# A change to a kernel

A Trainium2 kernel in raw Bass. Each change is traced through the code before it is run; then its result is given, and at the end why.

## The inputs

From the reference program:

~~~python
D_MODEL = 2048
BATCH = 1
SEQ = 256
DEPTH = 1
N_MEM = 256
EPS = 1e-6
CONV_WIDTH = D_MODEL
CONV_K = 31
GLA_HEADS = 4
GLA_DK = D_MODEL // 2
GLA_DV = D_MODEL
GLA_DKH = GLA_DK // GLA_HEADS
GLA_DVH = GLA_DV // GLA_HEADS
GLA_RANK = 16
GLA_TAU = 16.0
CHUNK = 64
MEM_HEADS = 4
MEM_HD = 128
MEM_WIDTH = MEM_HEADS * MEM_HD
N_BRANCH = 3
SPLIT_SIZES = [
    CONV_WIDTH,
    CONV_WIDTH,
    CONV_WIDTH,
    GLA_DK,
    GLA_DK,
    GLA_DV,
    GLA_DV,
    GLA_RANK,
    MEM_WIDTH,
    MEM_WIDTH,
    N_BRANCH * D_MODEL,
]
SPLITS = [int(s) for s in np.cumsum(SPLIT_SIZES)[:-1]]
D_IN = int(sum(SPLIT_SIZES))
_first_inputs = first_inputs
_narrow_inputs = first_inputs
N_HEADS = 16
HEAD_DIM = 128
N_KV_HEADS = 4
KV_REP = N_HEADS // N_KV_HEADS
D_ATTN = N_HEADS * HEAD_DIM
D_KV = N_KV_HEADS * HEAD_DIM
IDX_HEADS = 8
IDX_DIM = 64
TOPK_MAX = 256
Q_BLOCK = 128
SGU_CHUNK = 128
SGU_GROUPS = 16
D_SGU = D_MODEL
SGU_GROUP_DIM = D_SGU // SGU_GROUPS
D_FF = 4 * D_MODEL
def setup_inputs(seed=0):
    out = dict(first_inputs(seed))
    for name, value in second_inputs(seed + 1).items():
        if name != "x":
            out[name + "_2"] = value
    for name, value in third_inputs(seed + 2).items():
        if name != "x":
            out[name + "_3"] = value
    return out
def setup_inputs(seed=0):
    import zlib
    import numpy as np
    out = dict(_drawn_inputs(seed))
    spreads = {}
    factors = {}
    for name, (base, spread) in spreads.items():
        noise = np.random.default_rng([zlib.crc32(name.encode()), seed]).standard_normal(out[name].shape)
        drawn = base * np.exp(spread * noise) if base else spread * noise
        out[name] = __import__('jax').numpy.asarray(drawn.astype(out[name].dtype))
    for name, factor in factors.items():
        out[name] = (out[name] * factor).astype(out[name].dtype)
    return out
~~~

## The kernel

This version passes the check below. Parts that the changes do not touch are left out, as marked.

~~~python
from contextlib import ExitStack
import numpy as np
import concourse.bass as bass
from concourse import mybir
F32 = mybir.dt.float32
F32R = mybir.dt.float32r
ACT = mybir.ActivationFunctionType
ALU = mybir.AluOpType
AX = mybir.AxisListType
P = 128
T = 256
TT = T // P
# ... lines 13 to 16 left out
MEM_HEADS = 4
# ... lines 18 to 54 left out
class Stage:
    unit = 0
# ... lines 57 to 65 left out
def build(nc, ins, out, blocks):
    plan = stream_plan(blocks)
    units = [(name, u, kc, cols) for name, n, kc, cols in plan for u in range(n)]
    with ExitStack() as ctx:
# ... lines 70 to 98 left out
        quarters_done = sem("quarters_done")
# ... lines 100 to 109 left out
        st = Stage()
        st.gains, st.split_by = [], {}
        flow = []
        tables_at = -(-nc.sbuf_base // 32) * 32
        class Tables:
            def __init__(s):
                s.at = tables_at
# ... lines 117 to 119 left out
        class stage:
            def __init__(s):
                s.programs = {}
# ... lines 123 to 165 left out
        def prefetch(sp, g0, n):
            g, end = g0 + 2, min(g0 + n + 2, len(units))
            while g < end:
# ... lines 169 to 172 left out
                if pairs >= 2:
                    u0 = units[g][1]
                    with sp.Fori(0, pairs, 1) as i:
                        for j in range(2):
                            for h in range(2):
                                sp.wait_ge(quarters_done, 8 * i + (4 * (g + j) + 2 * h - 6))
# ... lines 179 to 181 left out
                for _ in range(run):
                    for h in range(2):
                        sp.wait_ge(quarters_done, 4 * g + 2 * h - 6)
# ... lines 185 to 200 left out
        def unit_work(eng, quarter, g0, i2, j, epilogue, split, late):
# ... lines 202 to 207 left out
            if not late:
# ... lines 209 to 211 left out
            if late:
                epilogue(i2, j)
            split(i2, j)
        def all_units(eng, quarter, g0, n, epilogue, split, late):
            other = g0 + n >= len(units) or units[g0 + n][2:] != units[g0][2:]
            looped = n - 2 if other else n
            if looped >= 4:
                assert n % 2 == 0
                with eng.Fori(0, looped // 2, 1) as i:
                    for j in range(2):
                        unit_work(eng, quarter, g0, 2 * i, j, epilogue, split, late)
            else:
                looped = 0
            for u in range(looped, n):
                unit_work(eng, quarter, g0, u - u % 2, u % 2, epilogue, split, late)
        def pe_body(pe, g0, rhs, natural, fresh=None):
# ... lines 228 to 230 left out
            def body(i2, j, quarters=range(4)):
# ... lines 232 to 234 left out
                for q in quarters:
# ... lines 236 to 257 left out
                    sweep([(wlo, r_hi)], False, True).then_inc(quarters_done, 1)
# ... lines 259 to 263 left out
        class Prod:
            def __init__(s, name, rhs, kind, dst=None, src=None, bias=None, scale=1.0, natural=False, at=0, after=False, rows=P, step=2, split=None, needs_loads=False, sums=None, also=None, before=None, gain=None, feeds=None, groups=None):
                s.g0 = st.unit
                assert units[s.g0][:2] == (name, 0), (units[s.g0], name)
                s.n = [x[1] for x in plan if x[0] == name][0]
                st.unit += s.n
                s.rhs, s.kind, s.dst, s.src, s.bias, s.scale, s.natural, s.at = rhs, kind, dst, src, bias, scale, natural, at
                s.after, s.rows, s.step = after, rows, step
                s.before = before
                s.also = also
                s.feeds = feeds
                s.written = None
                s.late = units[s.g0][2] < DC
                s.gain = gain
                s.split, s.needs_loads = split, needs_loads
                s.act0, s.mid0 = st.gated, st.mids
                s.split0 = st.splits
                s.fresh = by_quarter(*st.split_by[after if type(after) is str else "last"]) if after else None
                if feeds and len(feeds[2]) == 2:
                    st.gains.append(feeds[2])
                if split or feeds:
                    st.splits += s.n
                    st.split_by[name] = st.split_by["last"] = (st.splits, groups or s.n)
                s.sums, s.sq0, s.added0 = sums, norm_base[0], st.added
                if sums is not None:
                    st.added += s.n + 1
                    norm_base[0] += s.n
                    norm_base[1] += 1
                if kind not in ACT_ONLY + DVE_ONLY:
                    st.gated += s.n
                if kind in ("silu_mul", "gate_add", "mul_add", "relu2"):
                    st.mids += s.n
# ... lines 296 to 338 left out
            def act(s, act):
                all_units(act, round_weights, s.g0, s.n, lambda i2, j: s.act_epilogue(act, i2, j), lambda i2, j: s.act_split(act, i2, j), s.late)
# ... lines 341 to 344 left out
            def part(s, quarter, epilogue, eng, u, part):
                g = s.g0 + u
                if part == 3 and not s.late:
# ... lines 348 to 352 left out
                if part == 3 and s.late:
# ... lines 354 to 398 left out
            def act_epilogue(s, act, i2, j):
# ... lines 400 to 402 left out
                act.wait_ge(quarters_done, 4 * i2 + (4 * (s.g0 + j) + 4))
# ... lines 404 to 418 left out
                    for c in range(2):
                        o = s.dst[:, bass.ds(2 * i2 + (2 * j + c + s.at), 1), :].rearrange("p a t -> p (a t)")
                        a = nc.scalar.activation(o, ps[:, c, :], ACT.Sigmoid if s.kind == "sig" else ACT.Identity,
                                                 bias=vec(s.bias[0], 2 * i2 + (2 * j + c + s.bias[1])) if s.bias else 0.0)
                    a.then_inc(bank_free, 1)
                    return
                if s.also is not None:
                    nc.scalar.activation(s.chunks(s.also, i2, j), s.chunks(s.also, i2, j), ACT.Sigmoid)
                act.wait_ge(bank_free, i2 + (s.g0 + j + 1))
                if s.kind in ("gate_set", "gate_add") and s.bias:
                    for c in range(2):
                        a = nc.scalar.activation(tmp[slot][:, c, :], ps[:, c, :], ACT.Sigmoid,
                                                 bias=vec(s.bias[0], 2 * i2 + (2 * j + c + s.bias[1])))
                else:
                    f = {"sig_mul": ACT.Sigmoid, "silu": ACT.Sigmoid, "silu_mul": ACT.Sigmoid, "gate_set": ACT.Sigmoid, "gate_add": ACT.Sigmoid, "relu2": ACT.Relu}[s.kind]
                    a = nc.scalar.activation(tmp[slot][:, :, :], ps, f)
                a.then_inc(act_ready, 1)
            def dve(s, dve):
                if s.feeds and len(s.feeds[2]) == 2:
                    g, h = (vecs[:, VEC_AT[x]:VEC_AT[x] + DC] for x in s.feeds[2])
                    nc.vector.tensor_tensor(small[:, 0:DC], g, h, ALU.mult).then_inc(gains_in, 1)
                    dve.wait_ge(gains_in, st.gains.index(s.feeds[2]) + 1)
                if s.sums is not None:
                    if s.gain:
                        g = vecs[:, VEC_AT[s.gain]:VEC_AT[s.gain] + DC]
                        nc.vector.tensor_tensor(small[:, 40:40 + DC], g, g, ALU.mult)
                        nc.vector.memset(stat[:, 2:4, :], 0.0)
                    nc.vector.memset(stat[:, 0:2, :], 0.0).then_inc(squares_added, 1)
                if s.kind not in ACT_ONLY:
                    dve.wait_ge(bank_free, s.g0 + 2)
                all_units(dve, rest_of_weights, s.g0, s.n, lambda i2, j: s.dve_epilogue(dve, i2, j), lambda i2, j: s.dve_split(dve, i2, j), s.late)
            def dve_epilogue(s, dve, i2, j):
                if s.kind in ACT_ONLY:
                    return
                slot, ps, d = s.views(i2, j)
                dve.wait_ge(bank_free, i2 + (s.g0 + j + 2))
                if s.kind == "scaled":
                    dve.wait_ge(quarters_done, 4 * i2 + (4 * (s.g0 + j) + 4))
                    nc.vector.scalar_tensor_tensor(out=d, in0=ps, scalar=s.scale, in1=by_token(2), op0=ALU.mult, op1=ALU.mult).then_inc(bank_free, 1)
                    return
                if s.kind == "resid":
                    dve.wait_ge(quarters_done, 4 * i2 + (4 * (s.g0 + j) + 4))
                    nc.vector.tensor_tensor(d, ps, d, ALU.add).then_inc(bank_free, 1)
                    return
                if s.kind == "bias_mul":
                    dve.wait_ge(quarters_done, 4 * i2 + (4 * (s.g0 + j) + 4))
                    for c in range(2):
                        o = s.dst[:, bass.ds(2 * i2 + (2 * j + c), 1), :].rearrange("p a t -> p (a t)")
                        a = nc.vector.scalar_tensor_tensor(out=o, in0=ps[:, c, :], scalar=vec(s.bias, 2 * i2 + (2 * j + c)) if s.bias else 0.0,
                                                           in1=o, op0=ALU.add, op1=ALU.mult)
                    a.then_inc(bank_free, 1)
                    return
                if s.kind == "mul_add":
                    dve.wait_ge(quarters_done, 4 * i2 + (4 * (s.g0 + j) + 4))
                    nc.vector.tensor_tensor(tmp2[slot][:, :, :], ps, s.src[:, bass.ds(2 * i2 + (2 * j + s.at), 2), :], ALU.mult).then_inc(dve_mid, 1)
                    dve.wait_ge(dve_mid, i2 + (s.mid0 + j + 1))
                    nc.vector.tensor_tensor(d, tmp2[slot][:, :, :], d, ALU.add).then_inc(bank_free, 1)
                    return
                if s.written:
                    dve.wait_ge(s.written, 2 * (i2 + j) + 2)
                dve.wait_ge(act_ready, i2 + (s.act0 + j + 1))
                t = tmp[slot][:, :, :]
                if s.kind == "sig_mul":
                    last = nc.vector.tensor_tensor(d, t, d, ALU.mult)
                elif s.kind == "silu":
                    last = nc.vector.tensor_tensor(d, ps, t, ALU.mult)
                elif s.kind == "relu2":
                    nc.vector.tensor_tensor(tmp2[slot][:, :, :], t, t, ALU.mult).then_inc(dve_mid, 1)
                    dve.wait_ge(dve_mid, i2 + (s.mid0 + j + 1))
                    last = nc.vector.tensor_tensor(d, tmp2[slot][:, :, :], by_token(2), ALU.mult)
                elif s.kind == "gate_set":
                    last = nc.vector.tensor_tensor(d, t, s.src[:, bass.ds(2 * i2 + 2 * j, 2), :], ALU.mult)
                else:
                    if s.kind == "silu_mul":
                        a = nc.vector.tensor_tensor(tmp2[slot][:, :, :], ps, t, ALU.mult)
                    else:
                        a = nc.vector.tensor_tensor(tmp2[slot][:, :, :], t, s.src[:, bass.ds(2 * i2 + 2 * j, 2), :], ALU.mult)
                    a.then_inc(dve_mid, 1)
                    dve.wait_ge(dve_mid, i2 + (s.mid0 + j + 1))
                    last = nc.vector.tensor_tensor(d, tmp2[slot][:, :, :], d,
# ... lines 499 to 513 stand in the diff
                    p.sp(sp)
                if late:
                    sp.wait_ge(*s.loads_after)
                for src, dst in s.loads:
                    sp.dma_start(dst, ins[src] if type(src) is str else src).then_inc(s.loaded, 16)
                for p in s.prods[late:]:
                    p.sp(sp)
                if s.loads:
                    sp.wait_ge(s.loaded, 16 * len(s.loads))
            def pe(s, pe):
                if s.ahead:
                    s.ahead[0].pe_unit(pe, s.ahead[1])
                for p in s.prods:
                    p.pe(pe)
            def act(s, act):
                if s.pre:
                    s.pre.act(act)
                if s.ahead:
                    s.ahead[0].act_unit(act, s.ahead[1])
                for p in s.prods:
                    p.act(act)
            def dve(s, dve):
                if s.pre:
                    s.pre.dve(dve)
                if s.dve_pre:
                    s.dve_pre(dve)
                if s.ahead:
                    s.ahead[0].dve_unit(dve, s.ahead[1])
                if s.dve_body:
                    s.dve_body(dve, s.prods)
                    return
                for p in s.prods:
                    if p.needs_loads:
                        dve.wait_ge(s.loaded, 16 * len(s.loads))
                    if p.before:
                        dve.wait_ge(bank_free, p.g0 + 2)
                        p.before(dve)
                    p.dve(dve)
        def products(*args, **kw):
            run = Run(*args, **kw)
            with stage() as block:
                @block.sync
                def _(sp):
                    run.sp(sp)
                @block.tensor
                def _(pe):
                    run.pe(pe)
                @block.scalar
                def _(act):
                    run.act(act)
                @block.vector
                def _(dve):
                    run.dve(dve)
            return run
        class Split:
            def __init__(s, groups, make, raw, hi, lo):
                s.groups, s.make, s.raw, s.hi, s.lo = groups, make, raw, hi, lo
                s.made0, s.split0 = st.made, st.splits
                st.made += groups
                st.splits += groups
                st.split_by["last"] = (st.splits, groups)
            def act(s, act):
                for q in range(s.groups):
                    act.wait_ge(split_in, s.made0 + q + 1)
                    nc.scalar.activation(s.hi(q), s.raw(q), ACT.Copy).then_inc(split_hi, 1)
            def dve(s, dve):
                s.make(dve, 0).then_inc(split_in, 1)
                for q in range(s.groups):
                    if q + 1 < s.groups:
                        s.make(dve, q + 1).then_inc(split_in, 1)
                    dve.wait_ge(split_hi, s.split0 + q + 1)
                    nc.vector.tensor_tensor(s.lo(q), s.raw(q), s.hi(q).bitcast(F32), ALU.subtract).then_inc(split_done, 1)
        def G(*a, **k):
            return (a, k)
        nstage = [0]
        def stage_sems(*names):
            nstage[0] += 1
            return [sem(f"s{nstage[0]}_{n}") for n in names]
        def linker(eng, chain):
            count = [0]
            def link(x):
                count[0] += 1
                x.then_inc(chain, 1)
                eng.wait_ge(chain, count[0])
            return link
# ... lines 599 to 744 left out
        def first_product(lead, then, gain, src, split, sums, factors, opening=None, mid=None, loads=(), dve_body=None):
# ... lines 746 to 754 left out
            run = Run(*then, loads=loads, dve_body=dve_body)
# ... lines 756 to 760 left out
            with stage() as block:
                @block.sync
                def _(sp):
# ... lines 764 to 766 left out
                    if mid:
# ... lines 768 to 770 left out
                        sp.wait_ge(quarters_done, 4 * (lead.g0 + lead.n))
                    for src_in, dst_in in loads:
# ... lines 773 to 809 left out
                def _(dve):
# ... lines 811 to 847 left out
                    if dve_body:
                        dve_body(dve, run.prods)
# ... lines 850 to 853 left out
            return (run.loaded if loads else None), (spilled if mid else None)
        class Opening:
            def __init__(s, x, squares, split, gain):
                s.x, s.squares, s.split, s.gain = x, squares, split, gain
                s.x_in = stage_sems(*[f"x_in{q}" for q in range(4)])
                s.vecs_in, s.consts = stage_sems("vecs_in", "consts_in")
                st.splits += 4
                st.split_by["last"] = (st.splits, 4)
                norm_base[0] += 4
# ... lines 863 to 925 left out
        def attention(nh, qk, v, o, pbuf, ptbuf, mask=None, causal=False, side=(), gate=None, split=None, quarters=None, act_first=None, dve_between=None, loads=None, table=None):
            (qk_done, mx_done, exp_done, p_done, chain, tr_done, trc_done, o_done, oc_done) = stage_sems(
                "qk_done", "mx_done", "exp_done", "p_done", "dve_chain", "tr_done", "trc_done", "o_done", "oc_done")
            ready = 4 * st.unit + 2
            side = [Prod(*p[0], **p[1]) for p in side]
            quarters = quarters or 4 * sum(p.n for p in side)
            split0 = st.splits
            if gate:
                (gate_sig,) = stage_sems("gate_sig")
                st.splits += nh
                st.split_by["last"] = (st.splits, nh)
# ... lines 937 to 941 left out
            with stage() as block:
                @block.sync
                def _(sp):
                    for n, p in enumerate(side):
                        if n and loads:
                            loads(sp, qk_done)
                        p.sp(sp)
                @block.tensor
                def _(pe):
# ... lines 951 to 961 left out
                    for h in range(nh):
# ... lines 963 to 975 left out
                        if h:
                            pe.wait_ge(oc_done, h)
# ... lines 978 to 981 left out
                        mm.then_inc(o_done, 1)
                @block.vector
                def _(dve):
# ... lines 985 to 1012 left out
                    def output(h):
                        dve.wait_ge(o_done, h + 1)
                        if gate is None:
                            nc.vector.tensor_copy(o(h), psa[:, 3, 0:T]).then_inc(oc_done, 1)
                        else:
                            nc.vector.tensor_tensor(o(h), psa[:, 3, 0:T], gate[2](h), ALU.mult).then_inc(oc_done, 1)
# ... lines 1019 to 1041 left out
                def _(act):
# ... lines 1043 to 1051 left out
                    def rounded(h):
                        act.wait_ge(oc_done, h + 1)
# ... lines 1054 to 1060 left out
                    for h in range(nh):
# ... lines 1062 to 1068 left out
                        if h >= 2:
                            act.wait_ge(o_done, h - 1)
# ... lines 1071 to 1077 left out
            return side, qk_done, o_done, oc_done
        S = arena
        H = pair(1, 0)
        state = {"x": ins["x_t"]}
        def enter(gain, then, **kw):
            split = (arena_r[1], arena_r[0])
            (name, _, _), lead = then[0][0], dict(then[0][1])
            if st.unit == 0:
                opening = Opening(S[0], S[7], (arena_r[4], arena_r[8]), gain)
                first = G(name, pair(4, 8), "scaled", after=True, **lead)
                return first_product(first, then[1:], gain, S[0], split, None, lambda c: vcol(gain, c), opening=opening, **kw)
            src, gain1, feeds, sums = state["left"]
            spill = nc.dram_tensor(f"residual_{gain}", (P, DC, T), F32, kind="Internal").ap()
            state["x"] = spill
            first = G(name, pair(*feeds), "scaled", after=True, **lead)
            return first_product(first, then[1:], gain, src, split, sums, lambda c: small[:, c:c + 1], mid=(spill, S[8], gain1), **kw)
        def block_1(own):
            sb = own.sb
            masks = sb("level_masks", [P, 8, P])
            stt = sb("gla_scores", [P, 2, T])
            alpha_t, wal2 = S[4][0:16, 8, :], S[4][0:16, 12:16, :].rearrange("p c t -> p (c t)")
            U, CV = S[3], S[5]
            (conv_step,) = stage_sems("conv_step")
            K31 = 31
            def taps(dve, group, a, b):
                def ch(buf, cc, lo, hi):
                    return buf[:, bass.ds(4 * group + cc, 1), lo:hi].rearrange("p a t -> p (a t)")
                for n in range(a, b):
                    lag, cc = n // 4, n % 4
                    w = vecs[:, bass.ds(group * (4 * K31) + (VEC_AT["dw_w"] + cc * K31 + K31 - 1 - lag), 1)]
                    if lag == 0:
                        x = nc.vector.tensor_scalar(ch(CV, cc, 0, T), ch(U, cc, 0, T), w, vec("dw_b", 4 * group + cc), ALU.mult, ALU.add)
                    else:
                        dve.wait_ge(conv_step, group * (4 * K31) + (4 * (lag - 1) + cc + 1))
                        x = nc.vector.scalar_tensor_tensor(out=ch(CV, cc, lag, T), in0=ch(U, cc, 0, T - lag), scalar=w,
                                                           in1=ch(CV, cc, lag, T), op0=ALU.mult, op1=ALU.add)
                    x.then_inc(conv_step, 1)
            def first_taps(dve, prods):
                (conv_b,) = prods
                dve.wait_ge(bank_free, conv_b.g0 + 2)
                for u in range(2):
                    conv_b.dve_unit(dve, u)
                dve.wait_ge(bank_free, conv_b.g0 + 2 + 2)
                n = 4 * (conv_b.n - 2)
                for u in range(2, conv_b.n):
                    for part in range(4):
                        conv_b.dve_part(dve, u, part)
                        i = 4 * (u - 2) + part
                        taps(dve, 0, i * 4 * K31 // n, (i + 1) * 4 * K31 // n)
            def other_taps(dve, prods):
                g0, rounds = prods[0].g0, DC // 4 - 1
                dve.wait_ge(bank_free, g0 + 2)
                n = 4 * sum(p.n for p in prods) // rounds
                with dve.Fori(0, rounds, 1) as r:
                    for i in range(n):
                        rest_of_weights(dve, (n // 4) * r, g0 + (i + 2) // 4, (i + 2) % 4)
                        taps(dve, r + 1, i * 4 * K31 // n, (i + 1) * 4 * K31 // n)
            enter("ln_in_g", (G("conv_a", H, "copy", dst=U), G("conv_b", H, "sig_mul", dst=U)), dve_body=first_taps)
            QK, V = S[6], S[7]
            Vn = V[:, :, :].rearrange("p c t -> p (c t)").rearrange("p (t n) -> p t n", t=TT)
            tables = products(G("gla_q", H, "copy", dst=QK, scale=1.0 / 16, step=4), G("gla_k", H, "copy", dst=QK, at=2, step=4),
                              G("gla_v", H, "copy", dst=Vn, natural=True), G("gate0", H, "sig", dst=Y, bias=("b_gate", 0)), dve_body=other_taps,
                              loads=(("level_masks", masks[:, :, :]), ("w_alpha2", wal2)))
            quarter = lambda buf: (lambda q: buf[:, 4 * q:4 * q + 4, :])
            gated = Split(4, lambda dve, q: nc.vector.tensor_tensor(quarter(CV)(q), quarter(CV)(q), quarter(U)(q), ALU.mult),
                          quarter(CV), quarter(arena_r[8]), quarter(arena_r[5]))
            summed = stage_sems("z_done", "z_abs", "z_log", "decays_in")
            layer_norm_silu(CV, "conv_ln_g", "conv_ln_b", S[8], G("conv_z", H, "silu", dst=U), U, gated, lambda q: (conv_step, 4 * K31 * (q + 1)),
                            (G("alpha", H, "copy_small", dst=alpha_t), G("conv_out", pair(8, 5), "bias_mul", after=True, dst=Y, bias="b_conv_out")),
                            lambda alpha: log_decays(alpha, alpha_t, wal2, tables, *summed))
            o_used, top_done = gated_linear_attention(QK, Vn, masks, stt, tables, summed[3])
            O = QK
            M, MH, MQ, MV = S[4], pair(7, 4), S[6], S[5]
            gla_output(O, CV, M, o_used, top_done)
            MVn = MV[:, 0:4, :].rearrange("p c t -> p (c t)").rearrange("p (t n) -> p t n", t=TT)
            products(G("mem_q", H, "copy", dst=MQ, at=4, scale=float(128 ** -0.5)),
                     G("mem_k", MH, "copy", after=True, dst=MQ), G("mem_v", MH, "copy", dst=MVn, natural=True))
            def mem_qk(h, ps):
                for t in range(TT):
                    mm = nc.tensor.matmul(ps[:, t * T:(t + 1) * T], MQ[:, 4 + h, t * P:(t + 1) * P], MQ[:, h, :], start=True, stop=True)
                return mm
            PB = S[8][:, 0:4, :].rearrange("p (b t) s -> p b t s", b=2)
            PT = S[8][:, 4:8, :].rearrange("p (b t) s -> p b t s", b=2)
            _, _, o_done, oc_done = attention(MEM_HEADS, mem_qk, lambda h, s: MVn[:, s, h * P:(h + 1) * P], lambda h: MQ[:, 8 + h, :], PB, PT,
                                        side=(G("gate2a", H, "sig", dst=Tm, bias=("b_gate", 32)),))
            X = S[5]
            by_pairs = [g for c in range(4) for g in (
                G(f"gate2b{c}", H, "sig", dst=Tm, at=8 + 2 * c, bias=("b_gate", 40 + 2 * c)),
# ... lines 1166 to 1172 stand in the diff
            def z_pe(pe):
                pe.wait_ge(tables.loaded, 32)
                pe.wait_ge(bank_free, alpha.g0 + 3)
                for c in range(8):
                    mm = nc.tensor.matmul(psa[:, c // 2, (c % 2) * T:(c % 2 + 1) * T], wal2[:, c * P:(c + 1) * P],
                                          alpha_t, start=True, stop=True)
                mm.then_inc(z_done, 1)
            def z_act(act, n):
                if n == 11:
                    act.wait_ge(z_abs, 9)
                    nc.scalar.activation(LA[:, 0:8, :], LA[:, 0:8, :], ACT.Exp).then_inc(z_log, 1)
                if n == 13:
                    act.wait_ge(z_log, 1)
                    nc.scalar.activation(LA[:, 8:16, :], LA[:, 0:8, :], ACT.Ln, bias=1.0).then_inc(z_log, 1)
            def z_dve(dve, n):
                v = nc.vector
                if 4 <= n < 8:
                    if n == 4:
                        dve.wait_ge(z_done, 1)
                    for c in (2 * n - 8, 2 * n - 7):
                        v.tensor_scalar(B[:, c, :], psa[:, c // 2, (c % 2) * T:(c % 2 + 1) * T], vcol("b_alpha", c), None, ALU.add).then_inc(z_abs, 1)
                if n == 9:
                    dve.wait_ge(z_abs, 8)
                    v.scalar_tensor_tensor(out=LA[:, 0:8, :], in0=B[:, 0:8, :], scalar=-1.0, in1=B[:, 0:8, :], op0=ALU.mult, op1=ALU.min).then_inc(z_abs, 1)
                if n == 11:
                    dve.wait_ge(z_abs, 9)
                    v.tensor_scalar(B[:, 0:8, :], B[:, 0:8, :], 0.0, 1.0 / 16, ALU.min, ALU.mult).then_inc(z_abs, 1)
                if n == 16:
                    dve.wait_ge(z_abs, 10)
                    dve.wait_ge(z_log, 2)
                    v.scalar_tensor_tensor(out=LA[:, 0:8, :], in0=LA[:, 8:16, :], scalar=-1.0 / 16, in1=B[:, 0:8, :], op0=ALU.mult, op1=ALU.add).then_inc(z_abs, 1)
                if 18 <= n < 26:
                    c = n - 18
                    if c == 0:
                        dve.wait_ge(z_abs, 11)
                    v.tensor_tensor_scan(B[:, c, :], LA[:, c, :], LA[:, c, :], 0.0, ALU.add, ALU.bypass).then_inc(decays_in, 1)
            return z_pe, z_act, z_dve
        def gla_output(O, CV, M, o_used, top_done):
            b_sq, b_sums, b_in, b_root, _, _ = norm_base
            gla_z = Prod("gla_z", H, "silu_mul", dst=CV, split=(arena_r[8], arena_r[5]), also=Tm)
            state["gla_z"] = gla_z
            gla_out = Prod("gla_out", pair(8, 5), "mul_add", after=True, dst=Y, src=Tm)
            mem = make_split(M, M, DC, "mem_ln_g", (arena_r[7], arena_r[4]))
            mem_in, folds = stage_sems("mem_in", "squares_folded")
            squares, mem_squares = S[8], S[6]
            n = 4
            mean = psa[:, 0:2, :].rearrange("p b (k t) -> p (b k) t", k=2)
            with stage() as block:
                @block.sync
                def _(sp):
                    gla_z.sp(sp)
                    sp.wait_ge(o_used, 16)
                    sp.dma_start(M[:, :, :], ins["mem_t"]).then_inc(mem_in, 16)
                    gla_out.sp(sp)
                @block.scalar
                def _(act):
                    act.wait_ge(top_done, GLA_HEADS)
                    for h in range(GLA_HEADS):
                        act.wait_ge(o_used, 4 * h + 4)
                        nc.scalar.activation(squares[:, 4 * h:4 * h + 4, :], O[:, 4 * h:4 * h + 4, :], ACT.Square).then_inc(sq_ready, 1)
                        if h < 2:
                            gla_z.act_part(act, 0, h)
                    gla_z.act_part(act, 0, 2)
                    gla_z.act_part(act, 0, 3)
                    root(act, b_in + 1, stat[:, 0:4, :])
                    for u in range(1, gla_z.n):
                        gla_z.act_part(act, u, 0)
                        gla_z.act_part(act, u, 1)
                        gla_z.act_split(act, u - 1 - (u - 1) % 2, (u - 1) % 2)
                        gla_z.act_part(act, u, 2)
                        gla_z.act_part(act, u, 3)
                    gla_z.act_split(act, gla_z.n - 2, 1)
                    for u in range(gla_out.n):
                        for part in range(4):
                            gla_out.act_part(act, u, part)
                            if u == 1:
                                act.wait_ge(mem_in, 16)
                                nc.scalar.activation(mem_squares[:, 4 * part:4 * part + 4, :], M[:, 4 * part:4 * part + 4, :], ACT.Square).then_inc(sq_ready, 1)
                            if u == 3 and part == 0:
                                root(act, b_in + 2)
# ... lines 1253 to 1340 left out
        def gated_linear_attention(QK, Vn, masks, stt, tables, decays_in):
# ... lines 1342 to 1344 left out
            diff_ready, exp_ready, links, top_done, ops_ready, levels_done, scores_ready, o_done, o_used = stage_sems(
                "diff_ready", "exp_ready", "dve_links", "top_done", "ops_ready", "levels_done", "scores_ready", "o_done", "o_used")
# ... lines 1347 to 1351 left out
            with stage() as block:
# ... lines 1353 to 1356 left out
                def _(dve):
# ... lines 1358 to 1385 left out
                    def output(h, c):
                        dve.wait_ge(o_done, 4 * h + c + 1)
# ... lines 1388 to 1390 left out
                    dve.wait_ge(quarters_done, 4 * side.g0)
# ... lines 1392 to 1463 left out
                def _(pe):
# ... lines 1465 to 1468 left out
                    for h in range(GLA_HEADS):
# ... lines 1470 to 1494 left out
                        for c in range(4):
# ... lines 1496 to 1499 left out
                            nc.tensor.matmul(bank[:, P:T], Vn[:, 1, col:col + P], stt[:, 1, P:T], start=False, stop=True).then_inc(o_done, 1)
# ... lines 1501 to 1509 left out
        def rwkv(own):
# ... lines 1511 to 1518 left out
            tables, spilled = enter("g_pre_3", (G("rwkv_rk", H, "copy", dst=RK), G("rwkv_v", H, "copy", dst=VD),
                     G("rwkv_da", H, "copy", dst=AA, at=12, rows=96)),
                     loads=(("head_ones", blk[:, :]), ("rwkv_w2", S[7][0:96, :, :]), ("chunk_masks", masks64[:, :, :, :]),
# ... lines 1522 to 1652 left out
        def rwkv_scan(own, scan, RK, VD, LW, AA, scan_masks, stored, tables):
            sb = own.sb
            early, late = [[S[7], 0], [S[8], 0]], [[S[6], 0]]
# ... lines 1656 to 1671 left out
            for d in range(2):
# ... lines 1673 to 1684 left out
                q.M1 = carve(late, 512).rearrange("p (c k n) -> p c k n", c=NCH, k=2)
                q.M2 = carve(late, 512).rearrange("p (c k n) -> p c k n", c=NCH, k=2)
                q.SQ1 = two(carve(late, 512))
                q.B = [by(carve(late, 256)) for _ in range(2)]
# ... lines 1689 to 1708 left out
            def product(pe, u, q, piece):
# ... lines 1710 to 1712 left out
                if piece == 2:
# ... lines 1714 to 1718 left out
                    x.then_inc(quarters_done, 1)
# ... lines 1720 to 1731 left out
            def product_out(act, u):
                act.wait_ge(quarters_done, 4 * (unit0 + u) + 4)
# ... lines 1734 to 1945 left out
            with stage() as block:
# ... lines 1947 to 1999 left out
                def _(dve):
                    for it in range(NC8):
                        ahead = it + 1 < NC8
                        for n, (name, _, a) in enumerate(STEPS):
# ... lines 2004 to 2013 left out
                            if name == "gram" and ahead:
# ... lines 2015 to 2017 left out
                            if name in ("d8", "b8") and ahead:
                                keys(dve, it + 1, 0 if name == "d8" else 1)
                            if name in ("cz", "tt") and ahead:
# ... lines 2021 to 2210 left out
        def mla(own):
# ... lines 2212 to 2247 left out
            products(G("mla_q_rope", QL, "copy", after=True, dst=RO, scale=scale), G("mla_q_nope", QL, "copy", dst=QN, scale=scale),
                     G("mla_k_nope", KL, "copy", dst=QN, at=8), G("mla_v", KL, "copy", dst=VN, natural=True), dve_body=rotated, sp_first=table_in)
# ... lines 2250 to 2257 left out
            PB = S[4][:, 0:4, :].rearrange("p (b t) s -> p b t s", b=2)
            PT = S[4][:, 4:8, :].rearrange("p (b t) s -> p b t s", b=2)
            (gate_mla,), _, o_done, _ = attention(8, qk, lambda h, s: VN[:, s, h * P:(h + 1) * P], lambda h: OA[:, h, :], PB, PT,
                      side=(G("gate_mla", H, "sig", dst=S[7]),), quarters=28, split=(arena_r[2], arena_r[3]),
                      gate=([S[k][:, 8:12, :] for k in (4, 3)], [S[k][:, 12:16, :] for k in (4, 3)], lambda h: S[4 - h % 2][:, 8 + h // 2, :]))
            ending = products(G("br_mla", pair(2, 3), "mul_add", after=True, dst=S[8], src=S[7], split=(arena_r[5], arena_r[8])),
                              G("w_out_3", pair(5, 8), "copy", after=True, dst=Tm, sums=S[4]), loads=((state["x"], S[6][:, :, :]),),
                              loads_after=(o_done, 8), ahead=(gate_mla, 7))
# ... lines 2266 to 2332 left out
        def sparse_attention(own, tri):
# ... lines 2334 to 2342 left out
            tables, spilled = enter("norm1_g_2", (G("sa_q", H, "copy", dst=Q, scale=float(128 ** -0.5)), G("sa_k", H, "copy", dst=KI),
                     G("sa_v", H, "copy", dst=VN, natural=True), G("sa_qi", H, "copy", dst=KI, at=4),
                     G("sa_ki", H, "copy_small", dst=KI[0:72, 9, :])),
                     loads=(("bucket_onehot", onehot), ("rel_bias", rel[:, :]), ("exchange", exch[:, :]),
# ... lines 2347 to 2464 left out
            PB = S[8][:, 0:4, :].rearrange("p (b t) s -> p b t s", b=2)
            PT = S[8][:, 4:8, :].rearrange("p (b t) s -> p b t s", b=2)
# ... lines 2467 to 2537 left out
            def loads(sp, qk_done):
# ... lines 2539 to 2541 left out
            (_, gate_a), qk_done, o_done, oc_done = attention(
                NH, qk, lambda h, s: VN[:, s, (h // (NH // NKV)) * P:(h // (NH // NKV) + 1) * P], lambda h: Q[:, h, :], PB, PT, mask=MK, causal=True,
                side=(G("sgu_v", H, "copy_groups", natural=True, dst=VS), G("gate_a", H, "sig_mul", dst=Q)), quarters=60,
                act_first=act_first, dve_between=dve_between, loads=loads, table=(dma_b, 48))
            gate_a.written = oc_done
# ... lines 2547 to 2551 left out
            with stage() as block:
# ... lines 2553 to 2560 left out
                def _(pe):
# ... lines 2562 to 2571 left out
                    for q in range(4):
                        gate_a.pe_quarter(pe, 7, q)
                        if q == 1:
                            pe.wait_ge(oc_done, NH)
# ... lines 2576 to 2734 left out
    for d, (after, before) in enumerate(((row < col, row > col), (row > col, row < col))):
# ... lines 2736 to 2758 left out
~~~

## The check

Each version is built for the chip and then run in the instruction-level simulator with its race detector on. The run must end, and the outputs must be finite and agree with the reference within bounds. A version can fail by a data race, a semaphore race, a deadlock, NaN or inf, wrong values, a read of memory that it has not written, or a refusal by the build. The simulator fills memory that was never written with NaN and refuses most reads of bytes that still belong to an earlier tile.

## Change 1, to the kernel above

~~~diff
--- before.py
+++ after.py
@@ -499,15 +499,15 @@
                                                    ALU.mult if s.kind == "silu_mul" else ALU.add)
                 last.then_inc(bank_free, 1)
         class Run:
-            def __init__(s, *args, dve_body=None, loads=(), pre=None, dve_pre=None, loads_after=None, sp_first=None, ahead=None):
+            def __init__(s, *args, dve_body=None, loads=(), pre=None, dve_pre=None, loads_after=None, loads_at=1, sp_first=None, ahead=None):
                 s.sp_first, s.ahead = sp_first, ahead
                 s.prods = [Prod(*a[0], **a[1]) for a in args]
                 s.dve_body, s.loads, s.pre, s.dve_pre = dve_body, loads, pre, dve_pre
-                s.loads_after = loads_after
+                s.loads_after, s.loads_at = loads_after, loads_at
                 if loads:
                     (s.loaded,) = stage_sems("loaded")
             def sp(s, sp):
-                late = 1 if s.loads_after else 0
+                late = s.loads_at if s.loads_after else 0
                 if s.sp_first:
                     s.sp_first(sp)
                 for p in s.prods[:late]:
@@ -1166,7 +1166,7 @@
                 G(f"mem_out{c}", pair(8, 6, 8, 12), "mul_add", after="mem_z" if c == 0 else False, dst=Y, at=4 * c, src=Tm, split=(arena_r[4], arena_r[2]), groups=8 if c == 3 else None))]
             ending = products(G("mem_z", H, "silu_mul", dst=MQ, at=8, split=(arena_r[8], arena_r[6])), *by_pairs,
                      G("w_out", pair(4, 2), "resid", after=True, dst=X, needs_loads=True, sums=S[7], gain="final_g", feeds=(arena_r[6], arena_r[3], ("final_g", "norm1_g_2"))), loads=((state["x"], X[:, :, :]),),
-                     loads_after=(o_done, MEM_HEADS), dve_pre=lambda dve: dve.wait_ge(oc_done, MEM_HEADS))
+                     loads_after=(quarters_done, 4 * st.unit + 1), loads_at=0, dve_pre=lambda dve: dve.wait_ge(oc_done, MEM_HEADS))
             state["left"] = (X, "final_g", (6, 3), ending.prods[-1])
         def log_decays(alpha, alpha_t, wal2, tables, z_done, z_abs, z_log, decays_in):
             B, LA = S[4], S[3]
~~~

### Trace

1. The diff, in order.
 - `Run.__init__` gains `loads_at=1`, stored as `s.loads_at`.
 - `Run.sp`: `late` changes from 1 to `s.loads_at` whenever `loads_after` is set.
 - The `ending` call of `block_1`: `loads_after` changes from `(o_done, MEM_HEADS)` to `(quarters_done, 4 * st.unit + 1)`, and `loads_at=0` is added. The DMA concerned fills `X[:, :, :]`, which is `S[5]`, from `state["x"]`.

2. Value of the new threshold. The keyword is evaluated before `Run` builds its Prods, so `st.unit` is still the first unit of `mem_z`, call it g. The threshold is 4g+1: one quarter of `mem_z` unit 0 finished.

3. Could that threshold hang SP if it were waited on ahead of `mem_z`'s own weight prefetch? `prefetch` starts at `g0 + 2`, so units g and g+1 are fetched by the preceding product, `gate2a`. Its last waits for unit g+1 are `4 * g + 2 * h - 6` with that unit's number: 4(g+1)-6 = 4g-2 and 4(g+1)-4 = 4g. The first quarter of `mem_z` would not need a load behind the wait. No cycle arises there.

4. Would the threshold cover the attention's reads if waited on? PE runs the `mem_z` quarter after the attention stage's matmuls, and the Trainium skill's TensorE page states that MATMULs start and complete in program order. As a value, 4g+1 would imply that the attention matmuls have finished.

5. Is the wait emitted? Running `Run.sp` with `loads_at=0`:
 - `late = s.loads_at if s.loads_after else 0` gives 0.
 - `for p in s.prods[:late]` is empty.
 - `if late:` is false, so `sp.wait_ge(*s.loads_after)` is never issued.
 - `sp.dma_start(dst, ...)` for X follows immediately.
 - `for p in s.prods[late:]` then runs all prods, starting with `mem_z`.
 So `late` is both the position and the guard, and position 0 switches the guard off. Step 4's ordering is absent from SP's program.

6. The `mla` call keeps the default `loads_at=1`: late is 1, the first prod goes first, then `(o_done, 8)` is waited on. Calls without `loads_after` still get late 0, as earlier. Neither changes.

7. What does SP's own earlier program impose on the X load? In `attention`, SP runs only `p.sp(sp)` for `gate2a`. Its last wait, by step 3, is quarters_done >= 4g, meaning all of `gate2a`'s quarters are done. `gate2a` covers chunks 0 to 7 of Tm in pairs, so 4 units and 16 quarters, spread over 4 heads by the default `quarters`. SP waits on no `o_done` and no `oc_done` there.

8. Who still uses `S[5]` then? `MV` is `S[5]`, and `MVn` is a view of its chunks 0 to 3. The attention's `v` argument is `lambda h, s: MVn[:, s, h * P:(h + 1) * P]`, read by PE in the output matmuls that end each head with `mm.then_inc(o_done, 1)`. Before these for h=3, PE waits `oc_done` >= 3. The X load writes all 16 chunks of `S[5]`, so it covers every byte of MVn.

9. Does quarters_done >= 4g imply the h=3 output matmuls are finished? The placement of the side quarters within a head (lines 951 to 975) is left out. The output matmul is the last thing of a head's iteration, so the final quarter would have to come after the head loop to cover it. The increment of a quarter says nothing about matmuls issued later. The removed wait for `o_done` at `MEM_HEADS` was the only printed line tying this DMA to those reads.

10. Could the stage boundary order them? The body of `stage` is left out. The printed calls carry their own cross-stage waits, such as `dve_pre=lambda dve: dve.wait_ge(oc_done, MEM_HEADS)` in this very call, and prefetches run ahead into the next stage's units. That points to engines flowing through stages without a barrier.

11. The consumer side: `w_out` has `needs_loads=True`, so DVE waits `loaded` >= 16 before using X. That covers read-after-load only. The new keyword is plain Python and the DMA operands are unchanged, so no build refusal follows.

12. Weighing. No hang follows, because the omitted wait blocks nothing. The first fault is the DMA writing `S[5]` while PE may still read `MVn` for the last head or heads, with nothing printed ordering the two. Wrong attention values may follow too, but the race detector should meet the unordered pair first. The remaining doubt is the unseen stage body and the quarter placement. The forecast is a data race.

Verdict before the run: it fails with a data race (chance of passing: 8 in 100).

### Result

The version failed with a data race.

~~~text
RaceCondition: Single-core race (core 0)
WRITE(arena5) without proper synchronization with prior op READ(arena5) which is PE instruction #8957, but this WRITE is only synchronized with PE instructions through #8956. The current op is SDMA packets on HWDGE queue of SP (qSPDynamicHW) engines 0,1,2,3,4,5,6,7,8,9,10,11,12,13,14,15 (#196 on engine 0).
Prior Instruction I-10060 :  PE Matmult wait:S[s8_oc_done]>=3 out=[dt.float32@ps_aux_set+1536:[[2048, 128], [1, 256]]] in=[dt.float32@arena8_set+1536:[[4096, 128], [1, 256]], dt.float32@arena5_set+384:[[4096, 128], [1, 128]]] start_tensor_calc=True stop_tensor_calc=False tile_size=(128, 128) tile_position=(0, 0) 
Current Instruction I-668 :  SP DMACopy out=[dt.float32@arena5_set:[[4096, 128], [1, 4096]]] in=[dt.float32@in_x_t_set:[[4096, 128], [1, 4096]]] queue=qSPDynamicHW mode=Copy oob_is_err=True cce_op=AluOpType.bypass single_packet=False ant_dge_precooked=True  update:S[s9_loaded]+=16
~~~

## Trying a fix

Step 5 found it: I-668 (#196) writes `arena5` behind no PE wait past #8956. Step 8 names its reader, #8957: `s8_oc_done` >= 3, offset 384, so h=3. The guard must test `loads_after`; the threshold and position 0 can stay.

~~~diff
--- before.py
+++ after.py
@@ -513,5 +513,5 @@
                 for p in s.prods[:late]:
                     p.sp(sp)
-                if late:
+                if s.loads_after:
                     sp.wait_ge(*s.loads_after)
                 for src, dst in s.loads:
~~~

The X load now waits for 4g+1, an increment PE makes after every attention matmul, so the reads of `MVn` are ordered before the write. The new risk is a deadlock, since the wait precedes the prefetch of `mem_z`; its units 0 and 1 are already fetched by `gate2a`, and its first prefetch wait is 4g+2. The `mla` call behaves as before. Left-out lines of the quarter body leave a small doubt. Chance of passing: 93 in 100.

The patched version passed the check.

The run confirms that testing `loads_after` cures the race with the change's threshold and position 0 kept, and that the feared deadlock does not occur; it was not run on a chip. The whole change stays. The X load now waits for one `mem_z` quarter, slightly past the last attention matmul, and `mem_z`'s prefetch behind it would wait for 4g+2 anyway. No second place needs mending.

## Why change 1 failed

A DMA issued by SP may overwrite a buffer that a compute engine reads only after a semaphore wait or a barrier that covers the last such read, and a guard must test whether that wait exists, not where it stands. Before the change `late` was 1, so `mem_z`'s prefetch waits and the `o_done` wait both preceded the load. On a chip this could go wrong too: the Trainium skill's architecture page calls unsynchronised concurrent access to the same memory a real hazard.

The trace in hindsight. The forecast was right, and step 5 decided it: position 0 drops the wait as well as moving the load. Step 8 named the victim. One sentence of step 9 is false: the `o_done` wait was not the only printed line tying the load to those reads. In the kernel before the change the load also stood behind `mem_z`'s prefetch, whose waits by `4 * g + 2 * h - 6` begin at four times `mem_z`'s first unit plus 2; PE runs those quarters after the attention's matmuls. Steps 9 and 10 rested on left-out lines. The failing run settles both doubts for this pair of accesses: neither SP's earlier waits nor the stage boundary covered the read. Steps 3 and 4, on the threshold as a value, were tested only once the wait was issued: the patched version passed, with neither a hang nor a race.

To carry over. When a flag becomes a count or position that may be zero, check every place that tests it for truth: here position 0 silently removed the wait meant to keep a DMA off a buffer still being read by PE.
